# A change to a kernel

A Trainium2 kernel in Tile for eight cores. Each change is traced through the code before it is run; then its result is given, and at the end why.

## The inputs

From the reference program:

~~~python
D_MODEL = 2048
BATCH = 1
SEQ = 256
DEPTH = 1
BW = D_MODEL // 4
N_BRANCH = 3
HG_HEADS = 4
HG_DIM = BW // HG_HEADS
HG_CHUNK = 16
S5_GROUP = 16
S5_GROUPS = BW // S5_GROUP
S5_STATE = 64
DT_MIN = 0.001
DT_MAX = 0.1
SB_HEADS = 4
SB_DIM = BW // SB_HEADS
SB_BLOCK = 128
D_FF = 256 * ((8 * D_MODEL // 3 + 255) // 256)
CONV_W = 3
EPS = 1e-6
IN_COLS = 8 * BW + N_BRANCH * D_MODEL
kernel_name = "hybrid_hgrn2_s5_stickbreak_block"
_drawn_inputs = setup_float32
def setup_float32(seed: int = 0) -> dict:
    key = jax.random.key(0)
    ks = jax.random.split(key, 24)
    f32 = jnp.float32
    nrm = lambda k, shape, s: jax.random.normal(k, shape, f32) * s
    gain = lambda k, shape: 1.0 + 0.02 * jax.random.normal(k, shape, f32)
    return {
        "x": nrm(ks[0], (BATCH, SEQ, D_MODEL), 1.0),
        "w_in": nrm(ks[1], (DEPTH, D_MODEL, IN_COLS), D_MODEL ** -0.5),
        "norm_mix_g": gain(ks[2], (DEPTH, D_MODEL)),
        "hg_lb_logits": nrm(ks[3], (DEPTH, BW), 0.1),
        "hg_norm_g": gain(ks[4], (DEPTH, BW)),
        "s5_a_re": -0.5 + nrm(ks[5], (DEPTH, S5_GROUPS, S5_STATE), 0.01),
        "s5_a_im": math.pi * jnp.arange(S5_STATE, dtype=f32) + nrm(ks[6], (DEPTH, S5_GROUPS, S5_STATE), 0.01),
        "s5_b_re": nrm(ks[7], (DEPTH, S5_GROUPS, S5_STATE, S5_GROUP), (2 * S5_GROUP) ** -0.5),
        "s5_b_im": nrm(ks[8], (DEPTH, S5_GROUPS, S5_STATE, S5_GROUP), (2 * S5_GROUP) ** -0.5),
        "s5_c_re": nrm(ks[9], (DEPTH, S5_GROUPS, S5_GROUP, S5_STATE), (2 * S5_STATE) ** -0.5),
        "s5_c_im": nrm(ks[10], (DEPTH, S5_GROUPS, S5_GROUP, S5_STATE), (2 * S5_STATE) ** -0.5),
        "s5_d": nrm(ks[11], (DEPTH, BW), 1.0),
        "s5_log_dt": jax.random.uniform(ks[12], (DEPTH, S5_GROUPS), f32, math.log(DT_MIN), math.log(DT_MAX)),
        "s5_w_glu": nrm(ks[13], (DEPTH, BW, 2 * BW), BW ** -0.5),
        "sb_q_g": gain(ks[14], (DEPTH, SB_DIM)),
        "sb_k_g": gain(ks[15], (DEPTH, SB_DIM)),
        "w_branch": nrm(ks[16], (DEPTH, N_BRANCH, BW, D_MODEL), BW ** -0.5),
        "w_out": nrm(ks[17], (DEPTH, D_MODEL, D_MODEL), D_MODEL ** -0.5),
        "norm_ffn_g": gain(ks[18], (DEPTH, D_MODEL)),
        "w_up": nrm(ks[19], (DEPTH, D_MODEL, 2 * D_FF), D_MODEL ** -0.5),
        "conv_w": nrm(ks[20], (DEPTH, CONV_W, 2 * D_FF), CONV_W ** -0.5),
        "w_down": nrm(ks[21], (DEPTH, D_FF, D_MODEL), D_FF ** -0.5),
    }
def setup_float32(seed=0):
    import zlib
    import numpy as np
    out = dict(_drawn_inputs(seed))
    spreads = {}
    factors = {'norm_mix_g': 3.145,
     'hg_norm_g': 8.0,
     's5_a_re': 64.0,
     's5_a_im': 45.656,
     's5_b_re': 64.0,
     's5_b_im': 63.28,
     's5_c_re': 63.4,
     's5_c_im': 64.0,
     's5_log_dt': 46.64,
     'sb_q_g': 24.622,
     'sb_k_g': 26.676,
     'norm_ffn_g': 11.202}
    for name, (base, spread) in spreads.items():
        noise = np.random.default_rng([zlib.crc32(name.encode()), seed]).standard_normal(out[name].shape)
        drawn = base * np.exp(spread * noise) if base else spread * noise
        out[name] = __import__('jax').numpy.asarray(drawn.astype(out[name].dtype))
    for name, factor in factors.items():
        out[name] = (out[name] * factor).astype(out[name].dtype)
    return out
def setup_inputs():
    return {k: jnp.asarray(v).astype(jnp.bfloat16) for k, v in setup_float32(0).items()}
~~~

## The kernel

This version passes the check below. Parts that the changes do not touch are left out, as marked.

~~~python
import math
import ml_dtypes
import numpy as np
import concourse.bass as bass
import concourse.tile as tile
from concourse import mybir
F32 = mybir.dt.float32
BF = mybir.dt.bfloat16
AF = mybir.ActivationFunctionType
OP = mybir.AluOpType
ALL8 = ("core_a", "core_b", "hbm")
HEADS = ("core_a", "core_b")
# ... lines 13 to 30 left out
def _tables():
    b = ml_dtypes.bfloat16
    ident = np.eye(128, dtype=np.float32)
# ... lines 34 to 36 left out
    for h in LEVELS:
# ... lines 38 to 41 left out
        spans.append(same & (late | early))
    masks.append(s == t)
    spans.append(s <= t)
    spans.append(s > t)
# ... lines 46 to 56 left out
    bfa = ident.astype(b)
    bfc = np.concatenate([masks, spans, strict, tri], axis=1).astype(b)
    f32c = np.concatenate([gm.reshape(128, 8), gmc, np.tile(np.arange(256, dtype=np.float32), (128, 1))], axis=1)
    jt = np.stack([np.zeros((128, 1), np.float32), np.ones((128, 1), np.float32)])
    return bfa, bfc, f32c, jt
def kernel(tc, ins, outs):
    nc = tc.nc
    out = outs[0]
    G = [list(range(8))]
    PE, ACT, DVE, POOL, SP = nc.tensor, nc.scalar, nc.vector, nc.gpsimd, nc.sync
# ... lines 67 to 71 left out
    after = mybir.DependencyInfo(mybir.DependencyClass.Sync, mybir.DependencyReason.DATA)
    later = mybir.DependencyInfo(mybir.DependencyClass.NoSync, mybir.DependencyReason.DATA)
    def order(first, second):
        tc.add_manual_dep(second.ins, first.ins.name, later, reason="issue order")
    table_now, table_users = [None], []
    def table(name):
        p = ACT.preload_act_table_set(name)
        for u in table_users + table_now:
            if u is not None:
# ... lines 81 to 83 left out
    def act(*a, **k):
        i = ACT.activation(*a, **k)
        order(table_now[0], i)
        table_users.append(i)
        return i
    LOGEXP, TRIG, SILU = "natural_log_exp_and_others", "trig_and_small", "silu_and_others"
    pid = nc.partition_id()
    hd = pid // 2
    j = pid % 2
    from contextlib import ExitStack
# ... lines 94 to 105 stand in the diff
            with tc.collective(replica_groups=G, shared_outs=[dst], sems=1, stream=stream) as cc:
                (recv,) = cc.sems
                inc = cc.remote_dma_broadcast_einops(dst, src, remote_sem=recv, repeat=pat)
                cc.wait_inc(recv, inc, acquire=[dst])
        def alltoall(dst, src, pat, stream):
            with tc.collective(replica_groups=G, shared_outs=[dst], sems=1, stream=stream) as cc:
                (recv,) = cc.sems
                inc = cc.remote_dma_broadcast_einops(dst, src, remote_sem=recv, rearrange=pat)
                cc.wait_inc(recv, inc, acquire=[dst])
        chain, hold = [], [None]
        def wdma(dst, src, depth=3):
            i = SP.dma_start(out=dst, in_=src)
            if hold[0] is not None:
                tc.add_manual_dep(i.ins, hold[0].ins.name, after, reason="after the exchange")
                hold[0] = None
            if len(chain) >= depth:
                tc.add_manual_dep(i.ins, chain[-depth].ins.name, after, reason="bounded prefetch")
            chain.append(i)
            return i
        E = mybir.EngineType
        es.enter_context(tc.manual_schedule(engines={E.PE, E.DVE, E.Activation, E.SP}))
        wrm = S.tile([128, 512], BF, name="wrm")
        DVE.memset(wrm[:], 0.0)
        def keep_warm(n):
            pw = pg()
            for _ in range(n):
                PE.matmul(pw[:], lhsT=wrm[:, 0:128], rhs=wrm[:], start=True, stop=True)
        keep_warm(8)
        prowM = W.tile([16, 128], BF, name="prowM")
        prowS = W.tile([4, 128], BF, name="prowS")
        prow = W.tile([4, 128], BF, name="prow")
        prow2 = W.tile([40, 128], BF, name="prow2")
        DVE.memset(prow[:], 0.0)
        DVE.memset(prow2[:], 0.0)
        ldt = W.tile([1, 4], BF, name="ldt")
        ident_t = W.tile([128, 128], BF, name="ident")
        ident = ident_t[:]
        ACT.dma_start(out=ident, in_=bfa_d[:, :])
        ACT.dma_start(out=prowM[:], in_=ins["norm_mix_g"][0].rearrange("(r c) -> r c", c=128))
        ACT.dma_start(out=prowS[0:2], in_=ins["s5_a_re"][0].rearrange("(a g) n -> a (g n)", a=2))
        ACT.dma_start(out=prowS[2:4], in_=ins["s5_a_im"][0].rearrange("(a g) n -> a (g n)", a=2))
        f32_dma = ACT.dma_start(out=ldt[:], in_=ins["s5_log_dt"][:, :])
        f32c = W.tile([128, f32c_np.shape[1]], F32, name="f32c")
        table(LOGEXP)
        order(f32_dma, table_now[0])
        x = ins["x"]
        x_sb = W.tile([128, 2, 2048], BF, name="x_sb", tag="x_sb")
        w_in = ins["w_in"]
        w_pj = W.tile([128, 16, 512], BF, name="w_pj", tag="w_pj")
        def load_x(c):
            for h in range(2):
                wdma(x_sb[:, h, 1024 * c : 1024 * c + 1024], x[0, 128 * h : 128 * h + 128, 1024 * c : 1024 * c + 1024], 9)
        def load_pj(k, n, depth):
            wdma(
                w_pj[:, k : k + n],
                w_in[0, 128 * k : 128 * k + 128 * n, bass.ds(pid * 512, 512)].rearrange("(k p) c -> p k c", p=128),
                depth,
            )
# ... lines 164 to 181 stand in the diff
        onesb = W.tile([128, 128], BF, name="onesb")
        POOL.memset(onesb[:], 1.0)
        for ri, nm in ((0, "s5_c_re"), (1, "s5_c_im")):
            POOL.dma_start(out=c_sb[:, ri], in_=ins[nm][0].rearrange("g c n -> (g c) n"))
        POOL.dma_start(out=prow[0:1, 0:64], in_=ins["s5_d"][:, :])
        prm(1, ins["sb_q_g"][:, :])
        prm(2, ins["sb_k_g"][:, :])
        prm(3, ins["hg_norm_g"][:, :])
        identf = W.tile([128, 128], F32, name="identf")
        identf_t, identf = identf, identf[:]
        POOL.tensor_copy(identf, ident)
        jt = W.tile([128, 1], F32, name="jt")
        POOL.dma_start(out=jt[:], in_=jt_d[bass.ds(j, 1)].rearrange("a p c -> (a p) c"))
        w_ga = [W.tile([128, 16, 256], BF, name=f"w_ga{b}", tag=f"w_ga{b}") for b in range(3)]
        def load_gate(b, lo=0, hi=4):
            for q2 in range(lo, hi):
                wdma(
                    w_ga[b][:, 4 * q2 : 4 * q2 + 4],
                    w_in[0, 512 * q2 : 512 * q2 + 512, bass.ds(4096 + b * 2048 + pid * 256, 256)].rearrange("(k p) c -> p k c", p=128),
                )
        load_gate(0)
        bfc = W.tile([128, bfc_np.shape[1]], BF, name="bfc")
        load_gate(1, 0, 2)
        masks, spans, strict, trib = bfc[:, 0:1024], bfc[:, 1024:2176], bfc[:, 2176:2304], bfc[:, 2304:2432]
        hT = W.tile([128, 16, 256], BF, name="hT", tag="hT")
# ... lines 207 to 210 left out
        dskip, qgain, kgain, hgain = (prm_t[:, i : i + 1] for i in range(4))
        dtt, mag, th, tau, rnd, ss2, rstd, gq = (sm(n) for n in ("dtt", "mag", "th", "tau", "rnd", "ss2", "rstd", "gq"))
        nr, ni, den, rden, zr, zi, tmp, t2, t3 = (sm(n) for n in ("nr", "ni", "den", "rden", "zr", "zi", "tmp", "t2", "t3"))
# ... lines 214 to 242 stand in the diff
            DVE.tensor_scalar(dst, src, -1.0, 40.0, OP.mult, OP.min)
            act(dst, dst, AF.Exp)
        def sigmoid_b(dst):
            act(dst, dst, AF.Ln, bias=1.0)
            act(dst, dst, AF.Exp, scale=-1.0)
        if True:
            pp = ps(BF)
            PE.transpose(pp[:, 0:16], prowM[:], ident[0:16, 0:16])
            DVE.tensor_copy(mixg, pp[:, 0:16])
            sq_x = S.tile([128, 1024], BF, name="sq_x", tag="QF")
            def square(n):
                c, h = n // 2, n % 2
                ACT.activation(sq_x[:], x_sb[:, h, 1024 * c : 1024 * c + 1024], AF.Square, accum_out=ss[:, 2 * h + c : 2 * h + c + 1])
            def x_chunk(n):
                c, h = n // 2, n % 2
                nd = 5 + c
                pt, pa = ps(BF, 1024), ps(BF, 1024)
                for k in range(8):
                    dst = pt[:, 128 * k : 128 * k + 128] if k < nd else pa[:, 128 * (k - nd) : 128 * (k - nd) + 128]
                    PE.transpose(dst, x_sb[:, h, 1024 * c + 128 * k : 1024 * c + 128 * k + 128], ident)
                DVE.tensor_tensor(
                    hT[:, 8 * c : 8 * c + nd, 128 * h : 128 * h + 128],
                    pt[:, 0 : 128 * nd].rearrange("p (k t) -> p k t", k=nd),
                    mixg[:, 8 * c : 8 * c + nd].unsqueeze(2).to_broadcast([128, nd, 128]),
# ... lines 267 to 269 left out
            def x_rest(n, pa):
                c, h = n // 2, n % 2
                for k in range(5 + c, 8):
                    ACT.activation(
# ... lines 274 to 287 stand in the diff
            pa0 = x_chunk(0)
            x_rest(0, pa0)
            pa1 = x_chunk(1)
            x_rest(1, pa1)
            square(0)
            ldx = S.tile([1, 4, 64], BF, name="ldx")
            DVE.tensor_copy(ldx[:], ldt[:].unsqueeze(2).to_broadcast([1, 4, 64]))
            one1 = S.tile([1, 1], BF, name="one1")
# ... lines 296 to 307 stand in the diff
            DVE.tensor_scalar(tau[:], th[:], 1.0 / (2 * math.pi), None, OP.mult)
            DVE.tensor_tensor(tmp[:], li, li, OP.mult)
            DVE.tensor_scalar(rnd[:], tau[:], MAGIC, MAGIC, OP.add, OP.subtract)
            DVE.tensor_tensor(den[:], den[:], tmp[:], OP.add)
# ... lines 312 to 317 left out
            tr_ = W.tile([128, 2, 2, 2, 256], F32, name="tr_", tag="rv")
            turns, rr = tr_[:, 0], tr_[:, 1]
            tvec = f32c[:, 12:268]
            for i in range(2):
                DVE.tensor_scalar(turns[:, 1, i], tvec, tau[:, i : i + 1], None, OP.mult)
                DVE.tensor_scalar(turns[:, 0, i], tvec, tau[:, i : i + 1], 0.25, OP.mult, OP.add)
            pa2 = x_chunk(2)
            pa3 = x_chunk(3)
            DVE.tensor_tensor(ss2[:], ss[:, 0:4:2], ss[:, 1:4:2], OP.add)
            act(rstd[:], ss2[:], AF.Ln, scale=1.0 / 2048, bias=epsb[:])
            act(rstd[:], rstd[:], AF.Exp, scale=-0.5)
# ... lines 329 to 334 left out
            DVE.tensor_scalar(rr, turns, MAGIC, MAGIC, OP.add, OP.subtract)
# ... lines 336 to 338 left out
            act(cs1[:], cs1[:], AF.Sin, scale=2 * math.pi)
            act(cs[:], turns, AF.Sin, scale=2 * math.pi)
# ... lines 341 to 347 stand in the diff
            proj(3)
            DVE.tensor_tensor(nr[:], mag[:], cs1[:, 0:2], OP.mult)
            DVE.tensor_tensor(ni[:], mag[:], cs1[:, 2:4], OP.mult)
            DVE.tensor_scalar(nr[:], nr[:], -1.0, None, OP.add)
# ... lines 352 to 355 left out
            DVE.tensor_tensor(zr[:], zr[:], t2[:], OP.add)
# ... lines 357 to 361 left out
            zrb = zr[:].unsqueeze(2).to_broadcast([128, 2, 16])
            zib = zi[:].unsqueeze(2).to_broadcast([128, 2, 16])
            DVE.tensor_tensor(bb[:, 0], b_sb[:, 0], zrb, OP.mult)
            DVE.tensor_tensor(btm[:, 0], b_sb[:, 1], zib, OP.mult)
            DVE.tensor_tensor(bb[:, 1], b_sb[:, 1], zrb, OP.mult)
            DVE.tensor_tensor(btm[:, 1], b_sb[:, 0], zib, OP.mult)
            DVE.tensor_tensor(bb[:, 0], bb[:, 0], btm[:, 0], OP.subtract)
            DVE.tensor_tensor(bb[:, 1], bb[:, 1], btm[:, 1], OP.add)
            gmc = f32c[0:64, 8:12]
            ce = S.tile([64, 2, 4, 64], BF, name="ce")
            for ri in range(2):
                POOL.tensor_tensor(
                    ce[:, ri],
                    c_sb[:, ri].unsqueeze(1).to_broadcast([64, 4, 64]),
                    gmc.unsqueeze(2).to_broadcast([64, 4, 64]),
# ... lines 377 to 379 left out
            for i in range(2):
                POOL.tensor_copy(rb[:, 256 * i : 256 * i + 256], mag[:, i : i + 1].to_broadcast([128, 256]))
            POOL.memset(rb[:, 256:257], 0.0)
            snd = W.tile([128, 8, 256], F32, name="snd", tag="snd")
            for h in (0, 2):
                DVE.tensor_tensor(
                    snd[:, 2 * h : 2 * h + 4 : 2],
                    pj[h // 2][:].rearrange("p (h t) -> p h t", h=2),
                    rsb[:].unsqueeze(1).to_broadcast([128, 2, 256]),
# ... lines 389 to 394 left out
            for ri in range(2):
                for i in range(2):
                    DVE.tensor_tensor(
                        be[:, ri, i],
                        bb[:, ri, i].unsqueeze(1).to_broadcast([128, 4, 16]),
# ... lines 400 to 404 left out
            gtt = W.tile([128, 3, 2, 256], F32, name="gtt", tag="snd")
# ... lines 406 to 428 left out
            PE.transpose(pc[:, 512:516], prow[:], ident[0:4, 0:4])
# ... lines 430 to 435 left out
            DVE.tensor_scalar(ddiag[:], ident[0:64, 0:64], dskip[0:64], None, OP.mult)
            DVE.tensor_scalar(gq[:, 0:1], qgain, 128.0**-0.5, None, OP.mult)
            s5t = W.tile([128, 8, 512], BF, name="s5t", tag="x_sb")
# ... lines 439 to 447 left out
            DVE.tensor_tensor(vr, m1, m2, OP.add)
            DVE.tensor_tensor(vi, m3, m4, OP.subtract)
            yr, yi = Pb, Qb
            DVE.tensor_tensor_scan(yr, rb[:], vr, 0.0, OP.mult, OP.add)
            DVE.tensor_tensor_scan(yi, rb[:], vi, 0.0, OP.mult, OP.add)
            gates(34)
# ... lines 454 to 457 left out
            hold[0] = u_in
            wdma(bfc[:, 1024:2432], bfc_d[:, 1024:2432])
            load_gate(1, 2, 4)
            wdma(bfc[:, 0:1024], bfc_d[:, 0:1024])
            load_gate(2)
            w_glu = W.tile([64, 8, 2, 128], BF, name="w_glu")
            for gu in range(2):
                wdma(
                    w_glu[:, :, gu],
                    ins["s5_w_glu"][0, :, bass.ds(gu * 512 + hd * 128, 128)].rearrange("(r p) c -> p r c", p=64),
                )
            w_br = W.tile([128, 12, 256], BF, name="w_br")
            for q3 in (2, 0, 1):
                wdma(w_br[:, 4 * q3 : 4 * q3 + 4], ins["w_branch"][0].rearrange("b (k p) c -> p (b k) c", p=128)[:, 4 * q3 : 4 * q3 + 4])
            xcol = W.tile([128, 2, 256], BF, name="xcol")
            wdma(xcol[:], x[0, :, bass.ds(pid * 256, 256)].rearrange("(h p) c -> p h c", p=128))
            w_o = W.tile([128, 16, 256], BF, name="w_o")
            for q in range(4):
                wdma(w_o[:, 4 * q : 4 * q + 4], ins["w_out"][0, 512 * q : 512 * q + 512].rearrange("(k p) c -> p k c", p=128))
            w_up = [W.tile([128, 16, n], BF, name=f"w_up{b}") for b, n in enumerate((512, 960))]
            def load_up(b, gu, lo=0, hi=16):
                n, st = (448, 2) if b else (256, 4)
                for q in range(lo, hi, st):
# ... lines 481 to 486 stand in the diff
            act(lf[:], lf[:], AF.Exp, scale=-1.0)
            ACT.activation(qks[:, 128:384], rv[:, 6, :], AF.Square)
# ... lines 489 to 496 left out
            DVE.tensor_scalar(lg[:], rv[:, 3, 0:128], -1.0, 40.0, OP.mult, OP.min)
            kk_ = S.tile([128, 256], F32, name="kk_")
# ... lines 499 to 505 stand in the diff
            gates(6)
            p_lt = ps(BF, 1024)
            for a in range(4):
                PE.transpose(p_lt[:, 128 * a : 128 * a + 128], lhl[:, a // 2, 128 * (a % 2) : 128 * (a % 2) + 128], ident)
            lT = S.tile([128, 4, 128], BF, name="lT")
            act(qkr[:], qkr[:], AF.Exp, scale=-0.5)
# ... lines 512 to 520 left out
            POOL.tensor_scalar(kj[:], kb[:, 128:256], jt[:], None, OP.mult)
            msk = S.tile([128, 2, 128], F32, name="msk")
            POOL.tensor_copy(msk[:, 0], strict)
            POOL.tensor_copy(msk[:, 1], jt[:].to_broadcast([128, 128]))
            mskf = msk[:].rearrange("p a b -> p (a b)")
            tri = S.tile([128, 128], F32, name="tri")
            POOL.tensor_copy(tri[:], trib)
            p_y = ps()
# ... lines 529 to 534 left out
            c0 = 2 * math.sqrt(2 / math.pi)
            ysq = S.tile([64, 256], F32, name="ysq", tag="ysq")
            Fb = S.tile([128, 9, 128], BF, name="Fb")
            for l0, n, a in ((0, 4, 0), (4, 4, 0), (8, 1, 1)):
                p_d = ps()
# ... lines 540 to 543 left out
                if l0 == 0:
                    ACT.activation(ysq[:], p_y[0:64, 0:256], AF.Square, scale=math.sqrt(c0 * 0.044715))
# ... lines 546 to 549 left out
            DVE.scalar_tensor_tensor(ysq[:], ysq[:], c0, p_y[0:64, 0:256], OP.add, OP.mult)
            DVE.tensor_scalar(ysq[:], ysq[:], -1.0, 40.0, OP.mult, OP.min)
            QF = S.tile([128, 8, 128], BF, name="QF", tag="QF")
            KF = S.tile([128, 8, 128], BF, name="KF")
# ... lines 554 to 560 stand in the diff
            for a in range(4):
                PE.transpose(p_vt[:, 128 * a : 128 * a + 128], vfm[:, a // 2, 128 * (a % 2) : 128 * (a % 2) + 128], ident)
            za = S.tile([128, 256], F32, name="za", tag="sb1")
            act(ysq[:], ysq[:], AF.Exp)
            ACT.activation(za[:], p_z[:, 0:256], AF.Abs)
            act(ysq[:], ysq[:], AF.Ln, bias=1.0)
            act(za[:], za[:], AF.Exp, scale=-1.0)
            act(ysq[:], ysq[:], AF.Exp, scale=-1.0)
# ... lines 569 to 573 left out
            DVE.tensor_tensor(KF[:, 4:7], Fb[:, 4:7], kbb.to_broadcast([128, 3, 128]), OP.mult)
            DVE.tensor_tensor(QF[:, 4:8], Fb[:, 4:8], qbb.to_broadcast([128, 4, 128]), OP.mult)
            DVE.tensor_tensor(KF[:, 7], Fb[:, 8], kj[:], OP.mult)
            gate_out(0, gtt)
            aT = S.tile([64, 256], BF, name="aT")
            a_last = DVE.tensor_tensor(aT[:], p_y[0:64, 0:256], ysq[:], OP.mult)
            a_ev = W.tile([64, 8, 256], BF, name="a_ev", tag="a_ev")[:]
            allgather(a_ev, aT[:], "R p f -> S p R f", "a")
            late = POOL.dma_start(out=prow2[0:2], in_=ins["norm_ffn_g"][0].rearrange("(r c) -> r c", c=128))
            tc.add_manual_dep(late.ins, a_last.ins.name, after, reason="late parameters")
            cw = ins["conv_w"]
            for gu in range(2):
                for t in range(3):
                    i_ = POOL.dma_start(
                        out=prow2[2 + 15 * gu + 5 * t : 7 + 15 * gu + 5 * t],
                        in_=cw[0, t, bass.ds(gu * 5632 + pid * 704, 640)].rearrange("(i c) -> i c", c=128),
                    )
                    order(late, i_)
                i_ = POOL.dma_start(out=prow2[32:35, gu * 64 : gu * 64 + 64], in_=cw[0, :, bass.ds(gu * 5632 + pid * 704 + 640, 64)])
                order(late, i_)
            Pm = S.tile([128, 9, 128], BF, name="Pm", tag="B6")
            p_s = [ps(), ps()]
            gates(4)
            for l in range(8):
                dst = p_s[l // 4][:, 128 * (l % 4) : 128 * (l % 4) + 128]
                if l < 7:
                    PE.matmul(dst, lhsT=KF[:, l], rhs=QF[:, l], start=True, stop=True)
                else:
                    PE.matmul(dst, lhsT=kb[:, 0:128], rhs=qb[:], start=True, stop=True)
            p_s2 = ps()
            PE.matmul(p_s2[:, 0:128], lhsT=KF[:, 7], rhs=QF[:, 7], start=True, stop=True)
            gates(12)
            sp = S.tile([128, 256], F32, name="sp", tag="sb2")
            DVE.scalar_tensor_tensor(sp[:], p_z[:, 0:256], 0.0, za[:], OP.max, OP.add)
# ... lines 608 to 611 left out
            ACT.copy(zs[:], p_z[:, 0:256])
            p_c = ps()
# ... lines 614 to 619 left out
            gates(4)
            p_gl = ps()
            for gu in (1, 0):
                for r in range(8):
                    PE.matmul(p_gl[:, 128 * gu : 128 * gu + 128], lhsT=w_glu[:, r, gu], rhs=a_ev[:, r, bass.ds(j * 128, 128)], start=(r == 0), stop=(r == 7))
            gls = S.tile([128, 128], F32, name="gls")
# ... lines 626 to 632 stand in the diff
            p_o = ps()
            PE.matmul(p_o[:, 0:128], lhsT=vT[:, 1], rhs=Pm[:, 8], start=True, stop=False)
# ... lines 635 to 637 left out
            ACT.activation(osq[:], p_o[:, 0:128], AF.Square)
            gates(11)
            wgt = S.tile([128, 256], BF, name="wgt")
            DVE.tensor_tensor(wgt[:], zs[:], mskf, OP.mult)
# ... lines 642 to 648 stand in the diff
            DVE.tensor_copy(oc[:], p_oc[:, 0:128])
            allgather(evs[:, 2], oc[:], "R p f -> S p R f", "oc")
            orn = S.tile([128, 128], F32, name="orn")
            act(orn[:], p_n[:, 0:128], AF.Ln, scale=1.0 / 128, bias=epsb[:])
            act(orn[:], orn[:], AF.Exp, scale=-0.5)
            DVE.tensor_tensor(orn[:], orn[:], sgg[:], OP.mult)
            oa = S.tile([128, 128], BF, name="oa")
            oa_last = DVE.tensor_tensor(oa[:], p_o[:, 0:128], orn[:], OP.mult)
# ... lines 657 to 663 stand in the diff
            for b in (0, 1):
                act(gtt[:, b], gtt[:, b], AF.Tanh, scale=0.5)
            id2 = S.tile([128, 128], BF, name="id2")
# ... lines 667 to 740 stand in the diff
            w_dn = ins["w_down"][0].rearrange("(r f) c -> f r c", f=704)
            def w_d(i):
                return wdA[:, i] if i < 4 else wdB[:, i - 4]
            def load_dn(i):
                n = 64 if i == 5 else 128
# ... lines 746 to 752 stand in the diff
            actT = S.tile([128, 2, 256], BF, name="actT")
            slots = []
            for tag in ("x_sb", "w_ga2", "snd"):
                t_ = W.tile([128, 2, 8, 256], BF, name="ae_" + tag, tag=tag)
                slots += [t_[:, 0], t_[:, 1]]
            ub = W.tile([128, 8, 256], F32, name="ub", tag="hT")
# ... lines 759 to 763 left out
            def up_lhs(tile_id, k):
                kind, i = tile_id
                if kind == "m":
                    return w_up[1][:, k, 384:512]
# ... lines 768 to 777 stand in the diff
                c = ub[:, cnt[0] % 4]
                cnt[0] += 1
                DVE.scalar_tensor_tensor(c, pu[:, 0:256], taps[2], rs2[:], OP.mult, OP.mult)
# ... lines 781 to 804 stand in the diff
                    taps = [prm2[:, 32 + t : 33 + t] for t in range(3)]
                else:
                    base = 2 + (15 if kind == "u" else 0) + i
                    taps = [prm2[:, base + 5 * t : base + 5 * t + 1] for t in range(3)]
                c = up_conv(pus[tl], taps)
                at = actT[:, i % 2]
                if kind == "g":
                    sl[0] = ub[:, 4 + i % 2]
                    act(sl[0], c, AF.Silu)
# ... lines 814 to 851 stand in the diff
                if tl[0] == "g" and tl[1] >= 3:
                    down(tl[1] - 3)
            pm = [ps(), ps()]
# ... lines 855 to 858 left out
            cu = S.tile([64, 256], F32, name="cu", tag="ysq")
            for h in range(2):
# ... lines 861 to 867 stand in the diff
                DVE.scalar_tensor_tensor(c, pm[h][:, 0:128], taps[2], rs2[:, lo : lo + 128], OP.mult, OP.mult)
                DVE.scalar_tensor_tensor(c, um[:, 1 + lo : 129 + lo], taps[1], c, OP.mult, OP.add)
                DVE.scalar_tensor_tensor(c, um[:, lo : lo + 128], taps[0], c, OP.mult, OP.add)
                s_ = ub[0:64, 4, lo : lo + 128]
                act(s_, c[0:64], AF.Silu)
                DVE.tensor_copy(cu[:, lo : lo + 128], c[64:128])
                DVE.tensor_tensor(at[0:64, lo : lo + 128], s_, cu[:, lo : lo + 128], OP.mult)
                allgather(slots[5][0:64, :, lo : lo + 128], at[0:64, lo : lo + 128], "R p f -> S p R f", f"act5{h}")
            fe = W.tile([128, 2, 8, 256], BF, name="fe", tag="w_ga0")
            for i, h in ((2, 0), (3, 0), (2, 1), (4, 0), (5, 0)):
                down(i, (h,))
            fo = [S.tile([128, 256], BF, name=f"fo{h}") for h in range(2)]
# ... lines 880 to 888 stand in the diff
~~~

## The check

Each version is built for the chip and then run in the instruction-level simulator with its race detector on. The run must end, and the outputs must be finite and agree with the reference within bounds. A version can fail by a data race, a semaphore race, a deadlock, NaN or inf, wrong values, a read of memory that it has not written, or a refusal by the build. The simulator fills memory that was never written with NaN and refuses most reads of bytes that still belong to an earlier tile. Tile gives a tile its slot at its first write; tiles of one tag take their slots in the order in which the code first writes them, while other ready work may be reordered; a deadlock over slots is found when the kernel is built.

## Change 1, to the kernel above

~~~diff
--- before.py
+++ after.py
@@ -94,12 +94,15 @@
     with ExitStack() as es:
         W = es.enter_context(tc.sbuf_pool(name="w", bufs=1))
         S = es.enter_context(tc.sbuf_pool(name="s", bufs=1))
-        PS = es.enter_context(tc.psum_pool(name="ps", bufs=6))
+        PS = es.enter_context(tc.psum_pool(name="ps", bufs=5))
+        PX = es.enter_context(tc.psum_pool(name="px", bufs=1))
         PG = es.enter_context(tc.psum_pool(name="pg", bufs=2))
         def ps(dt=F32, n=512):
             return PS.tile([128, n], dt, name="ps", tag="ps")
         def pg(dt=F32, n=512):
             return PG.tile([128, n], dt, name="pg", tag="pg")
+        def px(dt=F32, n=512):
+            return PX.tile([128, n], dt, name="px", tag="px")
         def sm(name, n=2):
             return S.tile([128, n], F32, name=name)
         def allgather(dst, src, pat, stream):
@@ -164,18 +167,18 @@
         load_x(0)
         load_pj(0, 2, 9)
         load_pj(2, 2, 9)
+        wdma(f32c[:], f32c_d[:, :], 9)
         load_x(1)
         for k in range(4, 16, 2):
             load_pj(k, 2, 5)
+        b_sb = W.tile([128, 2, 2, 16], BF, name="b_sb")
+        for ri, nm in ((0, "s5_b_re"), (1, "s5_b_im")):
+            SP.dma_start(out=b_sb[:, ri], in_=ins[nm][0].rearrange("(a g) n c -> (g n) a c", a=2))
         w_su = W.tile([128, 16, 64], BF, name="w_su")
         wdma(w_su[:], w_in[0, :, bass.ds(2048 + pid * 64, 64)].rearrange("(k p) c -> p k c", p=128), 5)
         def prm(r, src):
             POOL.dma_start(out=prow[r : r + 1], in_=src)
-        b_sb = W.tile([128, 2, 2, 16], BF, name="b_sb")
         c_sb = W.tile([64, 2, 64], BF, name="c_sb")
-        for ri, nm in ((0, "s5_b_re"), (1, "s5_b_im")):
-            POOL.dma_start(out=b_sb[:, ri], in_=ins[nm][0].rearrange("(a g) n c -> (g n) a c", a=2))
-        POOL.dma_start(out=f32c[:], in_=f32c_d[:, :])
         ones = W.tile([128, 128], F32, name="ones")
         ones_t, ones = ones, ones[:]
         POOL.memset(ones, 1.0)
@@ -214,29 +217,30 @@
         ss = sm("ss", 4)
         MAGIC = 12582912.0
         DVE.memset(epsb[:], EPS)
+        gate_list = [(b, kh, ct, 8 * kh + k, 0, 256) for b in range(2) for kh in range(2) for ct in range(2) for k in range(8)]
+        gate_list += [(2, kh, ct, 8 * kh + k, 128 * h, 128) for h in range(2) for kh in range(2) for ct in range(2) for k in range(8)]
         gate_state = dict(n=0, tiles={})
         def gates(n):
-            for _ in range(n):
-                m = gate_state["n"]
-                if m >= 96:
-                    return
-                b, ct, k = m // 32, (m // 8) % 2, 8 * ((m // 16) % 2) + m % 8
-                if m % 32 == 0:
-                    gate_state["tiles"][b] = pg()
+            for b, kh, ct, k, t0, tn in gate_list[gate_state["n"] : gate_state["n"] + n]:
+                key = (b, t0)
+                first = key not in gate_state["tiles"]
+                if first:
+                    gate_state["tiles"][key] = ps() if t0 else pg()
+                c0 = tn * ct
                 PE.matmul(
-                    gate_state["tiles"][b][:, 256 * ct : 256 * ct + 256],
+                    gate_state["tiles"][key][:, c0 : c0 + tn],
                     lhsT=w_ga[b][:, k, 128 * ct : 128 * ct + 128],
-                    rhs=hT[:, k],
-                    start=(m % 32 == 0),
+                    rhs=hT[:, k, t0 : t0 + tn],
+                    start=first,
                     stop=(k == 15),
                     skip_group_check=True,
                 )
-                gate_state["n"] = m + 1
-        def gate_out(b, gtt):
+            gate_state["n"] += n
+        def gate_out(b, gtt, t0=0, tn=256):
             DVE.tensor_tensor(
-                gtt[:, b],
-                gate_state["tiles"][b][:].rearrange("p (c t) -> p c t", c=2),
-                rsb[:].unsqueeze(1).to_broadcast([128, 2, 256]),
+                gtt[:, b, :, t0 : t0 + tn],
+                gate_state["tiles"][(b, t0)][:, 0 : 2 * tn].rearrange("p (c t) -> p c t", c=2),
+                rsb[:, t0 : t0 + tn].unsqueeze(1).to_broadcast([128, 2, tn]),
                 OP.mult,
             )
         def sigmoid_a(dst, src):
@@ -274,14 +278,15 @@
                         hT[:, 8 * c + k, 128 * h : 128 * h + 128], pa[:, 128 * (k - 5 - c) : 128 * (k - 5 - c) + 128], AF.Copy, scale=mixg[:, 8 * c + k : 8 * c + k + 1]
                     )
             pj = [ps(), ps()]
-            def proj(q4):
+            def proj(q4, t0=0, tn=256):
                 for h in range(4):
                     for k in range(4 * q4, 4 * q4 + 4):
+                        c0 = 256 * (h % 2) + t0
                         PE.matmul(
-                            pj[h // 2][:, 256 * (h % 2) : 256 * (h % 2) + 256],
+                            pj[h // 2][:, c0 : c0 + tn],
                             lhsT=w_pj[:, k, 128 * h : 128 * h + 128],
-                            rhs=hT[:, k],
-                            start=(k == 0 and h % 2 == 0),
+                            rhs=hT[:, k, t0 : t0 + tn],
+                            start=(k == 0 and h % 2 == 0 and t0 == 0),
                             stop=(k == 15),
                             skip_group_check=True,
                         )
@@ -296,12 +301,13 @@
             DVE.memset(one1[:], 1.0)
             pp1 = ps(BF)
             PE.transpose(pp1[:, 0:4], prowS[:], ident[0:4, 0:4])
-            pl = ps()
+            pl = px()
             for i in range(2):
                 PE.matmul(pl[:, i : i + 1], lhsT=ldx[:, 2 * i : 2 * i + 2].rearrange("p a b -> p (a b)"), rhs=one1[:], start=True, stop=True)
             DVE.tensor_copy(prm_s[:], pp1[:, 0:4])
             act(dtt[:], pl[:, 0:2], AF.Exp)
-            proj(0)
+            proj(0, 0, 128)
+            proj(0, 128, 128)
             DVE.tensor_tensor(mag[:], lr, dtt[:], OP.mult)
             DVE.tensor_tensor(th[:], li, dtt[:], OP.mult)
             DVE.tensor_tensor(den[:], lr, lr, OP.mult)
@@ -341,7 +347,7 @@
             table(LOGEXP)
             proj(1)
             proj(2)
-            p_rb = ps()
+            p_rb = px()
             PE.matmul(p_rb[:, 0:256], lhsT=ones, rhs=dr[:], start=True, stop=True)
             rsb = S.tile([128, 256], F32, name="rsb")
             DVE.tensor_copy(rsb[:], p_rb[:, 0:256])
@@ -481,6 +487,7 @@
                     wdma(
                         w_up[b][:, q : q + st, (512 if b else 256) * gu : (512 if b else 256) * gu + n],
                         ins["w_up"][0, 128 * q : 128 * q + 128 * st, bass.ds(5632 * gu + pid * 704 + 256 * b, n)].rearrange("(k p) c -> p k c", p=128),
+                        5 if b else 3,
                     )
             qks = S.tile([128, 384], BF, name="qks")
             ACT.activation(qks[:, 0:128], rv[:, 5, 0:128], AF.Square)
@@ -499,7 +506,7 @@
             POOL.tensor_copy(qb[:], rv[:, 0, 0:128])
             POOL.tensor_copy(vfm[:, 0], rv[:, 2])
             POOL.tensor_copy(vfm[:, 1], rv[:, 7])
-            p_r = ps()
+            p_r = px()
             PE.matmul(p_r[:, 0:384], lhsT=onesb[:], rhs=qks[:], start=True, stop=True)
             qkr = S.tile([128, 384], F32, name="qkr", tag="sb2")
             act(qkr[:], p_r[:, 0:384], AF.Ln, scale=1.0 / 128, bias=epsb[:])
@@ -554,7 +561,7 @@
             kbb, qbb = kb[:, 0:128].unsqueeze(1), qb[:].unsqueeze(1)
             DVE.tensor_tensor(KF[:, 0:4], Fb[:, 0:4], kbb.to_broadcast([128, 4, 128]), OP.mult)
             DVE.tensor_tensor(QF[:, 0:4], Fb[:, 0:4], qbb.to_broadcast([128, 4, 128]), OP.mult)
-            p_z = ps()
+            p_z = px()
             for h in range(2):
                 PE.matmul(p_z[:, 128 * h : 128 * h + 128], lhsT=qkh[:, 128 + 128 * h : 256 + 128 * h], rhs=qkh[:, 0:128], start=True, stop=True)
             p_vt = ps(BF, 1024)
@@ -626,7 +633,7 @@
             sigmoid_a(gls[:], p_gl[:, 128:256])
             sigmoid_b(gls[:])
             ob = S.tile([128, 128], BF, name="ob")
-            DVE.tensor_tensor(ob[:], p_gl[:, 0:128], gls[:], OP.mult)
+            ob_last = DVE.tensor_tensor(ob[:], p_gl[:, 0:128], gls[:], OP.mult)
             evs = W.tile([128, 3, 8, 128], BF, name="evs", tag="evs")
             allgather(evs[:, 1], ob[:], "R p f -> S p R f", "ob")
             act(zs[:], zs[:], AF.Exp)
@@ -642,7 +649,7 @@
             p_oc = ps()
             PE.matmul(p_oc[:, 0:128], lhsT=vT[:, 2], rhs=wgt[:, 0:128], start=True, stop=False)
             PE.matmul(p_oc[:, 0:128], lhsT=vT[:, 3], rhs=wgt[:, 128:256], start=False, stop=True)
-            p_n = ps()
+            p_n = px()
             PE.matmul(p_n[:, 0:128], lhsT=onesb[:], rhs=osq[:], start=True, stop=True)
             DVE.scalar_tensor_tensor(sgg[:], rv[:, 3, 0:128], hgain, lg[:], OP.mult, OP.mult)
             oc = S.tile([128, 128], BF, name="oc")
@@ -657,7 +664,7 @@
             allgather(evs[:, 0], oa[:], "R p f -> S p R f", "oa")
             gates(64 - gate_state["n"])
             gate_out(1, gtt)
-            hold[0] = oa_last
+            hold[0] = ob_last
             load_up(0, 0)
             load_up(0, 1)
             table(SILU)
@@ -667,74 +674,88 @@
             POOL.tensor_scalar(id2[:], ident, 2.0, None, OP.mult)
             mer = S.tile([128, 2, 256], BF, name="mer")
             mer_ev = W.tile([128, 2, 8, 256], BF, name="mer_ev", tag="w_ga0")
-            def branch(b, ct):
+            x1_ev = W.tile([128, 2, 8, 256], BF, name="x1_ev", tag="w_ga1")
+            xp = W.tile([128, 2, 2, 256], BF, name="xp", tag="a_ev")
+            x1T, sq1 = xp[:, 0], xp[:, 1]
+            x1g = S.tile([128, 2, 256], BF, name="x1g")
+            def branch(b, h):
                 pbk = ps()
-                for k in range(4):
+                for ct in range(2):
+                    for k in range(4):
+                        PE.matmul(
+                            pbk[:, 128 * ct : 128 * ct + 128],
+                            lhsT=w_br[:, 4 * b + k, 128 * ct : 128 * ct + 128],
+                            rhs=evs[:, b, 2 * k + h],
+                            start=(k == 0 and ct == 0),
+                            stop=(k == 3),
+                            skip_group_check=True,
+                        )
+                g = gtt[:, b, :, 128 * h : 128 * h + 128]
+                DVE.scalar_tensor_tensor(g, g, 1.0, pbk[:, 0:256].rearrange("p (c t) -> p c t", c=2), OP.add, OP.mult)
+            def merge(h):
+                branch(0, h)
+                s = slice(128 * h, 128 * h + 128)
+                POOL.tensor_tensor(gtt[:, 0, :, s], gtt[:, 0, :, s], gtt[:, 1, :, s], OP.add)
+                branch(2, h)
+                i = DVE.tensor_tensor(mer[:, h].rearrange("p (c t) -> p c t", c=2), gtt[:, 0, :, s], gtt[:, 2, :, s], OP.add)
+                allgather(mer_ev[:, h], mer[:, h], "R p f -> S p R f", f"mer{h}")
+                return i
+            gates(128 - gate_state["n"] - 32)
+            for h in range(2):
+                branch(1, h)
+            gate_out(2, gtt, 0, 128)
+            act(gtt[:, 2, :, 0:128], gtt[:, 2, :, 0:128], AF.Tanh, scale=0.5)
+            gates(32)
+            _dump(tc, nc, 'g2', gtt)
+            merge(0)
+            gate_out(2, gtt, 128, 128)
+            act(gtt[:, 2, :, 128:256], gtt[:, 2, :, 128:256], AF.Tanh, scale=0.5)
+            mer_last = merge(1)
+            _dump(tc, nc, 'mer', mer)
+            _dump(tc, nc, 'evs', evs)
+            p_x1 = [ps(), ps()]
+            for h in range(2):
+                for o in range(2):
                     PE.matmul(
-                        pbk[:, 0:256],
-                        lhsT=w_br[:, 4 * b + k, 128 * ct : 128 * ct + 128],
-                        rhs=evs[:, b, 2 * k : 2 * k + 2].rearrange("p a t -> p (a t)"),
-                        start=(k == 0),
-                        stop=(k == 3),
-                    )
-                DVE.scalar_tensor_tensor(gtt[:, b, ct], gtt[:, b, ct], 1.0, pbk[:, 0:256], OP.add, OP.mult)
-            gates(12)
-            for ct in range(2):
-                branch(1, ct)
-            gates(96)
-            gate_out(2, gtt)
-            act(gtt[:, 2], gtt[:, 2], AF.Tanh, scale=0.5)
-            for ct in range(2):
-                branch(0, ct)
-                POOL.tensor_tensor(gtt[:, 0, ct], gtt[:, 0, ct], gtt[:, 1, ct], OP.add)
-            p_x1 = [ps(), ps()]
-            for o in range(2):
-                for h in range(2):
-                    PE.matmul(
-                        p_x1[o][:, 128 * h : 128 * h + 128],
+                        p_x1[h][:, 128 * o : 128 * o + 128],
                         lhsT=xcol[:, h, 128 * o : 128 * o + 128],
                         rhs=id2[:],
-                        start=(h == 0),
+                        start=(o == 0),
                         stop=False,
                         skip_group_check=True,
                     )
-            for ct in range(2):
-                branch(2, ct)
-                mer_last = DVE.tensor_tensor(mer[:, ct], gtt[:, 0, ct], gtt[:, 2, ct], OP.add)
-                allgather(mer_ev[:, ct], mer[:, ct], "R p f -> S p R f", f"mer{ct}")
             pp2 = pg(BF)
             PE.transpose(pp2[:, 0:40], prow2[:], ident[0:40, 0:40])
             prm2 = S.tile([128, 40], F32, name="prm2")
             DVE.tensor_copy(prm2[:], pp2[:, 0:40])
             gh = sm("gh")
             DVE.tensor_scalar(gh[:], prm2[:, 0:2], 0.5, None, OP.mult)
-            keep_warm(6)
-            xp = W.tile([128, 2, 2, 256], BF, name="xp", tag="a_ev")
-            x1T, sq1 = xp[:, 0], xp[:, 1]
-            x1g = S.tile([128, 2, 256], BF, name="x1g")
-            x1_ev = W.tile([128, 2, 8, 256], BF, name="x1_ev", tag="w_ga1")
+            keep_warm(3)
             hold[0] = mer_last
-            load_up(1, 0, 0, 4)
+            load_up(1, 0, 0, 8)
             p_ss = pg()
-            sum_sq = []
-            for o in range(2):
-                for ct in range(2):
+            for h in range(2):
+                for o in range(2):
                     for r in range(8):
-                        PE.matmul(
-                            p_x1[o][:, 0:256],
-                            lhsT=w_o[:, 2 * r + ct, 128 * o : 128 * o + 128],
-                            rhs=mer_ev[:, ct, r],
-                            start=False,
-                            stop=(ct == 1 and r == 7),
-                            skip_group_check=True,
-                        )
-            for o in range(2):
-                x1_last = DVE.tensor_scalar(x1g[:, o], p_x1[o][:, 0:256], gh[:, o : o + 1], None, OP.mult)
-                allgather(x1_ev[:, o], x1g[:, o], "R p f -> S p R f", f"x1{o}")
-                ACT.activation(sq1[:, o], p_x1[o][:, 0:256], AF.Square, scale=0.5)
-                sum_sq.append(o)
-            for o in range(2):
-                DVE.tensor_scalar(x1T[:, o], p_x1[o][:, 0:256], 0.5, None, OP.mult)
+                        for ct in range(2):
+                            PE.matmul(
+                                p_x1[h][:, 128 * o : 128 * o + 128],
+                                lhsT=w_o[:, 2 * r + ct, 128 * o : 128 * o + 128],
+                                rhs=mer_ev[:, h, r, 128 * ct : 128 * ct + 128],
+                                start=False,
+                                stop=(ct == 1 and r == 7),
+                                skip_group_check=True,
+                            )
+                x1_last = DVE.tensor_tensor(
+                    x1g[:, h].rearrange("p (o t) -> p o t", o=2),
+                    p_x1[h][:, 0:256].rearrange("p (o t) -> p o t", o=2),
+                    gh[:].unsqueeze(2).to_broadcast([128, 2, 128]),
+                    OP.mult,
+                )
+                allgather(x1_ev[:, h], x1g[:, h], "R p f -> S p R f", f"x1{h}")
+                ACT.activation(sq1[:, h], p_x1[h][:, 0:256], AF.Square, scale=0.5)
+            for h in range(2):
+                DVE.tensor_scalar(x1T[:, h], p_x1[h][:, 0:256], 0.5, None, OP.mult)
             table(LOGEXP)
             wdA = W.tile([128, 4, 8, 256], BF, name="wdA", tag="w_pj")
             wdB = W.tile([128, 2, 8, 256], BF, name="wdB", tag="rv")
@@ -746,7 +767,7 @@
                 wdma(w_d(i)[0:n, 0:4], w_dn[128 * i : 128 * i + n, 0:4])
                 wdma(w_d(i)[0:n, 4:8], w_dn[128 * i : 128 * i + n, 4:8])
             hold[0] = x1_last
-            load_up(1, 0, 4, 16)
+            load_up(1, 0, 8, 16)
             load_up(1, 1)
             for i in range(6):
                 load_dn(i)
@@ -768,10 +789,18 @@
                 if i < 2:
                     return w_up[0][:, k, (0 if kind == "g" else 256) + 128 * i :][:, 0:128]
                 return w_up[1][:, k, (0 if kind == "g" else 512) + 128 * (i - 2) :][:, 0:128]
-            def up_mm(pu, tile_id, o):
-                for r in range(8):
-                    mm = PE.matmul(pu[:, 0:256], lhsT=up_lhs(tile_id, 2 * r + o), rhs=x1_ev[:, o, r], start=(r == 0 and o == 0), stop=(r == 7 and o == 1))
-                return mm
+            def up_mm(pu, tile_id, t0, tn):
+                for k in range(16):
+                    rhs = x1_ev[:, :, k // 2, 128 * (k % 2) : 128 * (k % 2) + 128] if tn == 256 else x1_ev[:, t0 // 128, k // 2, 128 * (k % 2) : 128 * (k % 2) + 128]
+                    dst = pu[:, t0 : t0 + tn]
+                    PE.matmul(
+                        dst.rearrange("p (h t) -> p h t", h=2) if tn == 256 else dst,
+                        lhsT=up_lhs(tile_id, k),
+                        rhs=rhs,
+                        start=(k == 0 and t0 == 0),
+                        stop=(k == 15),
+                        skip_group_check=True,
+                    )
             def up_conv(pu, taps):
                 u = u0[:, cnt[0] % 2]
                 DVE.tensor_tensor(u[:, 2:258], pu[:, 0:256], rs2[:], OP.mult)
@@ -781,24 +810,28 @@
                 DVE.scalar_tensor_tensor(c, u[:, 1:257], taps[1], c, OP.mult, OP.add)
                 DVE.scalar_tensor_tensor(c, u[:, 0:256], taps[0], c, OP.mult, OP.add)
                 return c
+            def fin(h, c0, cn):
+                return p_f[2][:, 0:cn] if c0 == CA else p_f[h][:, c0 : c0 + cn]
+            CA = 192
             def down(i, halves=(0, 1), c0=0, cn=256):
                 n = rows[i]
-                for h in halves:
+                pieces = [(h, c, w) for h in halves for c, w in (((0, CA), (CA, 256 - CA)) if h and cn == 256 else ((c0, cn),))]
+                for h, c, w in pieces:
                     for r in range(8):
                         PE.matmul(
-                            p_f[h][:, c0 : c0 + cn],
+                            fin(h, c, w),
                             lhsT=slots[i][0:n, r, 128 * h : 128 * h + 128],
-                            rhs=w_d(i)[0:n, r, c0 : c0 + cn],
+                            rhs=w_d(i)[0:n, r, c : c + w],
                             start=False,
                             stop=(i == 5 and r == 7),
                             skip_group_check=True,
                         )
             tiles = [(kind, i) for i in range(5) for kind in "gu"] + [("m", 5)]
             pus, sl = {}, [None]
-            def up_mms(tl, o):
+            def up_mms(tl, t0=0, tn=256):
                 if tl not in pus:
                     pus[tl] = ps()
-                up_mm(pus[tl], tl, o)
+                up_mm(pus[tl], tl, t0, tn)
             def up_post(tl):
                 kind, i = tl
                 if kind == "m":
@@ -814,38 +847,47 @@
                 elif kind == "u":
                     DVE.tensor_tensor(at, sl[0], c, OP.mult)
                     allgather(slots[i], at, "R p f -> S p R f", f"act{i}")
-            for o in sum_sq:
-                up_mms(tiles[o], 0)
-                PE.matmul(p_ss[0:1, 0:256], lhsT=onesb[:, 0:1], rhs=sq1[:, o], start=(o == 0), stop=(o == 1))
+            for h in range(2):
+                up_mms(tiles[h], 0, 128)
+                for o in range(2):
+                    PE.matmul(
+                        p_ss[0:1, 128 * h : 128 * h + 128],
+                        lhsT=onesb[:, 0:1],
+                        rhs=sq1[:, h, 128 * o : 128 * o + 128],
+                        start=(o == 0 and h == 0),
+                        stop=(o == 1),
+                        skip_group_check=True,
+                    )
             ssr = S.tile([1, 256], F32, name="ssr")
             ss_last = DVE.tensor_copy(ssr[:], p_ss[0:1, 0:256])
             ss_ev = S.tile([8, 256], F32, name="ss_ev")
             allgather(ss_ev[:], ssr[:], "R p f -> S (R p) f", "ss")
-            up_mms(tiles[2], 0)
+            up_mms(tiles[2], 0, 128)
             for tl in tiles[0:3]:
-                up_mms(tl, 1)
+                up_mms(tl, 128, 128)
             p_rs = pg()
             PE.matmul(p_rs[:, 0:256], lhsT=ones[0:8, :], rhs=ss_ev[:], start=True, stop=True)
             act(rs2[:], p_rs[:, 0:256], AF.Ln, scale=1.0 / 2048, bias=epsb[:])
             act(rs2[:], rs2[:], AF.Exp, scale=-0.5)
             table(SILU)
-            p_f = [pg(), pg()]
+            p_f = [pg(), pg(), px()]
             for tl in tiles[0:3]:
                 up_post(tl)
             for tl in tiles[3:10]:
-                up_mms(tl, 0)
-                up_mms(tl, 1)
+                up_mms(tl)
                 if tl == ("u", 1):
                     for h in range(2):
                         for o in range(2):
-                            PE.matmul(
-                                p_f[h][:, 128 * o : 128 * o + 128],
-                                lhsT=x1T[:, o, 128 * h : 128 * h + 128],
-                                rhs=ident,
-                                start=(o == 0),
-                                stop=False,
-                                skip_group_check=True,
-                            )
+                            for c0, c1, tgt in ((0, 128, p_f[h]),) if o == 0 else (((0, 128, p_f[h]),) if h == 0 else ((0, CA - 128, p_f[h]), (CA - 128, 128, p_f[2]))):
+                                last = tgt is p_f[2]
+                                PE.matmul(
+                                    tgt[:, 0 : c1 - c0] if last else tgt[:, 128 * o + c0 : 128 * o + c1],
+                                    lhsT=x1T[:, h, 128 * o : 128 * o + 128],
+                                    rhs=ident[:, c0:c1],
+                                    start=(o == 0 or last),
+                                    stop=False,
+                                    skip_group_check=True,
+                                )
                 up_post(tl)
                 if tl == ("u", 3):
                     ACT.copy(w_up[1][:, :, 448:512], w_up[1][:, :, 896:960])
@@ -861,7 +903,7 @@
                 lo = 128 * h
                 for k in range(16):
                     PE.matmul(
-                        pm[h][:, 0:128], lhsT=up_lhs(("m", 5), k), rhs=x1_ev[:, k % 2, k // 2, lo : lo + 128], start=(k == 0), stop=(k == 15)
+                        pm[h][:, 0:128], lhsT=up_lhs(("m", 5), k), rhs=x1_ev[:, h, k // 2, 128 * (k % 2) : 128 * (k % 2) + 128], start=(k == 0), stop=(k == 15)
                     )
                 DVE.tensor_tensor(um[:, 2 + lo : 130 + lo], pm[h][:, 0:128], rs2[:, lo : lo + 128], OP.mult)
                 c = cm[:, lo : lo + 128]
@@ -880,9 +922,15 @@
             DVE.tensor_copy(fo[0][:], p_f[0][:, 0:256])
             allgather(fe[:, 0], fo[0][:], "R p f -> S p R f", "fo0")
             SP.dma_start(out=out[0, 0:128, :], in_=fe[:, 0].rearrange("p r c -> p (r c)"))
-            for q in range(2):
+            for c, w in ((0, CA), (CA, 256 - CA)):
                 for i in (3, 4, 5):
-                    down(i, (1,), 128 * q, 128)
-                DVE.tensor_copy(fo[1][:, 128 * q : 128 * q + 128], p_f[1][:, 128 * q : 128 * q + 128])
-                allgather(fe[:, 1, :, 128 * q : 128 * q + 128], fo[1][:, 128 * q : 128 * q + 128], "R p f -> S p R f", f"fo1{q}")
+                    down(i, (1,), c, w)
+                DVE.tensor_copy(fo[1][:, c : c + w], fin(1, c, w))
+                allgather(fe[:, 1, :, c : c + w], fo[1][:, c : c + w], "R p f -> S p R f", f"fo1{c}")
             SP.dma_start(out=out[0, 128:256, :], in_=fe[:, 1].rearrange("p r c -> p (r c)"))
+_n=[0]
+def _dump(tc,nc,name,ap):
+    if not isinstance(ap, bass.AP): ap=ap[:]
+    shp=list(ap.shape)
+    d=nc.dram_tensor(f"dbg_{name}", shp, ap.dtype, kind="Internal") if False else nc.declare_dram_parameter(f"dbg_{name}", shp, ap.dtype, isOutput=True)
+    nc.sync.dma_start(out=d[tuple(slice(None) for _ in shp)], in_=ap)
~~~

### Trace

1. The diff, hunk by hunk.
 - Pools: `PS` goes from 6 to 5 buffers, and `PX` with 1 buffer is added.
 - Loads: `f32c` moves to a `wdma` and `b_sb` moves to SP.
 - `gates` runs over `gate_list` of (b, kh, ct, k, t0, tn). Branch 2 is split into two token halves, with tiles keyed (b, t0). `gate_out` takes t0 and tn.
 - `proj` takes a token half.
 - `pl`, `p_rb`, `p_r`, `p_z` and `p_n` move to `px`.
 - `load_up` gets depth 5 for b=1. `hold[0] = ob_last` replaces `oa_last`.
 - Branch, merge and `x1` are reorganised by token half. `mer`, `mer_ev`, `x1g`, `x1_ev`, `xp` change from output-tile index to token-half index.
 - Three `_dump` calls write `gtt`, `mer` and `evs` to new DRAM parameters from SP.
 - `up_mm`, `p_ss`, the m tile and the final output follow the new layout. `p_f` gains a third tile from `px`, with the split at `CA = 192`.

2. PSUM space. 5 + 1 + 2 = 8 tiles of one bank: `[128, 512]` F32 is 2 KiB and `[128, 1024]` BF is 2 KiB. The Trainium skill's PSUM page gives 8 banks of 2 KiB, so the pools fit exactly.

3. Does the single `px` slot deadlock? Its tiles in order are `pl`, read by `act(dtt...)`; `p_rb`, read by the `rsb` copy; `p_r`, read by the Ln into `qkr`; `p_z`, read by Abs, `sp` and `ACT.copy(zs...)`; `p_n`, read by the Ln into `orn`; then `p_f[2]`. Each printed reader stands before the next tile's first write, so the slot passes on.

4. Does `ps` with 5 slots deadlock? At the x chunks there are two `pj` tiles, plus pt and pa per chunk. Chunks 2 and 3 want 2 + 4 = 6, but the fifth and sixth are pt3 and pa3, and pa3 can take the slot that the DVE read of pt2 releases, which needs nothing of pa3. Near `x1`, two `p_x1` and three `pus` make 5. `pg` holds `p_ss`, then `p_rs`, then two `p_f`, after `ssr` and `rs2` have read theirs. Hidden lines limit the count around `p_y`, but the printed ones show no cycle.

5. Parameter moves. `f32c` is declared earlier, before `table(LOGEXP)`, so the new `wdma` has its tile. `b_sb` is loaded before `DVE.tensor_tensor(bb[:, 0], b_sb[:, 0], zrb...)`. Both are Tile-tracked DMAs.

6. `proj(0, 0, 128)` then `proj(0, 128, 128)`. At t0=0, h=0, k=0 `start` clears the bank's bits. h=1 writes columns 256 to 383 with clear bits and overwrites. At t0=128 the columns 128 to 255 are still clear and overwrite. At t0=0, h=2 starts the other bank. The start flags are right.

7. `gates`, lengths. Branches 0 and 1 give 2·2·2·8 = 32 entries each, indices 0 to 63. Branch 2 gives 2·2·2·8 = 64, indices 64 to 127. Tile (2,0) covers 64 to 95 and (2,128) covers 96 to 127. The state moves by `gate_state["n"] += n`, without a guard.

8. Is n at most 64 at `gates(64 - gate_state["n"])`? The printed calls before it are 34, 6, 4, 12, 4, 11. Running sums: 34, 40, 44, 56, 60, 71. Hidden calls could only add. So n is at least 71 and the argument is −7 or lower. The old body used `for _ in range(n)`, which for −7 or lower does nothing and leaves 71 or more. The new slice, `gate_list[71 : 64]` by the printed calls, is also empty, but `gate_state["n"] += n` then sets n to 64.

9. Following that on. By the printed calls, the `gates(11)` call covered indices 60 to 70. Index 64 made tile (2,0) with `start=True`, and 65 to 70 added k=1 to 6 of ct=0. Next `gates(128 - gate_state["n"] - 32)` is `gates(32)` from 64, so indices 64 to 95 run. The key (2,0) exists, so `first` is False at index 64. By the skill's PSUM page a matmul without first_mm adds where the written bit is set. Those bits are set for columns 0 to 127. So at least k=0 to 6 enter twice for ct=0. `gates(32)` then covers 96 to 127 correctly.

10. Effect. `gate_out(2, gtt, 0, 128)` reads a logit in which at least 7 of 16 contraction blocks count twice, for at least half the columns and for half the tokens. `Tanh` with scale 0.5 turns that into a finite but different gate. It multiplies `pbk` in `branch(2, 0)`, enters `mer`, then the output projection, the norm and the FFN. The change in the logit is of the size of the logit itself, so it is not rounding.

11. `_dump(tc, nc, 'g2', gtt)` reads all of `gtt[:]`, while `gate_out(2, gtt, 128, 128)` comes later. Are `gtt[:, 2, :, 128:256]` written by then? No printed line writes them. `gtt` shares tag `snd` with an earlier tile. Lines 406 to 428 after its creation are left out, and the sources of `m1` to `m4` are not printed, so whether `gtt` is used as scratch first cannot be settled. A refused read is a real possibility here. The `mer` dump follows both merges, and the `evs` dump follows all three allgathers.

12. Layout of the exchange. `mer_ev[:, h, r, 128*ct:...]` matches `mer[:, h]` viewed as (c t), and `w_o[:, 2r+ct]` keeps its contraction index. `x1_ev[:, :, k//2, 128*(k%2):...]` gives (h, t) in token order. `p_x1[h]` starts at o=0 only, and o=1 overwrites clear columns.

13. `p_f` split. For h=1, o=1 the identity columns 0 to 63 go to `p_f[1]` columns 128 to 191, and 64 to 127 go to `p_f[2]` columns 0 to 63 with `start=True`. `down` uses (0,192) and (192,64) through `fin`, which map to the same places. Closed.

14. `hold[0] = ob_last`: the prefetch starts earlier, with slot reuse still tracked by Tile, so only timing moves.

15. Weighing. The repeated gate matmuls follow from printed counts on every schedule and give finite wrong values. The early dump of the unwritten half of branch 2 in `gtt` would be met sooner, but it hangs on hidden lines. The forecast is wrong values, with a refused read as the main alternative.

Verdict before the run: it gives wrong values (chance of passing: 4 in 100).

### Result

The version read memory that it had not written, or went out of bounds.

~~~text
concourse.bass_interp.WorkerFailure: Worker process crashed during simulation: 1 (exit code 1), 2 (exit code 1), 3 (exit code 1), 4 (exit code 1), 5 (exit code 1), 6 (exit code 1), 7 (exit code 1), 8 (exit code 1)
Worker 1 raised RuntimeError: Attempt to read data for sbuf tensor gtt_446 (id: 65) accessed memory that's potentially conflicting with
- snd_428 (line 389, id: 62)
(The other workers' errors are in this exception's `raised`, and on stderr.)
~~~

## Trying a fix

Step 11: `gtt_446` (id 65) reuses tag `snd`. The `g2` dump reads its unwritten quarter, still bytes of `snd_428` (id 62, line 389). All three debug dumps go, being no part of the computation. Step 9's replay is mended too, by never moving the count back.

~~~diff
--- before.py
+++ after.py
@@ -236,5 +236,5 @@
                     skip_group_check=True,
                 )
-            gate_state["n"] += n
+            gate_state["n"] += max(n, 0)
         def gate_out(b, gtt, t0=0, tn=256):
             DVE.tensor_tensor(
@@ -707,11 +707,8 @@
             act(gtt[:, 2, :, 0:128], gtt[:, 2, :, 0:128], AF.Tanh, scale=0.5)
             gates(32)
-            _dump(tc, nc, 'g2', gtt)
             merge(0)
             gate_out(2, gtt, 128, 128)
             act(gtt[:, 2, :, 128:256], gtt[:, 2, :, 128:256], AF.Tanh, scale=0.5)
             mer_last = merge(1)
-            _dump(tc, nc, 'mer', mer)
-            _dump(tc, nc, 'evs', evs)
             p_x1 = [ps(), ps()]
             for h in range(2):
~~~

Without the dump, every printed read of branch 2's second half follows its own `gate_out`. The gate count is no longer moved back, the next call runs on to 96, and the last 32 reach 128, so each matmul enters once. The build already accepted five `ps` slots and one `px` slot. The risk left is a hidden `gates` call that overruns a total, or a race later in the reorganised exchanges that the early stop hid. Chance of passing: 84 in 100.

The patched version passed the check.

The run shows that nothing the patch left in place fails the check; it was not run on a chip. The "unwritten quarter" is a sixth: 256 of 1536 values per partition. Removing the `g2` dump cures the refused read. The patch gives up all three debug outputs, though only `g2` was at fault. Below the second Tanh every element that it reads has been written, so moving it there should also end the refused read; no run tried this, and by then `merge(0)` has already rewritten the first half of branches 0 and 2. No run tested `max(n, 0)` alone.

## Why change 1 failed

The check's text and the message decide the case: the simulator refuses most reads of bytes that still belong to an earlier tile, and it refused this one. With `bufs=1` and one tag, `gtt` takes over the bytes of `snd`. Before the change no whole-tile dump stood there, and `gate_out(2, gtt)` filled branch 2 whole before its Tanh.

On a chip the dump would copy stale bytes into a debug parameter, `dbg_g2`, that nothing printed reads. `out` would be untouched by it, so here only the checker objects.

The trace in hindsight. The error is in step 15's ranking. Step 11 found the real fault: "No printed line writes them." It was then set aside because lines 406 to 428 might write `gtt` as scratch. The printed code pointed the other way: the first printed writer of that half is `gate_out(2, gtt, 128, 128)`, placed after the dump, and `tag="snd"` shows whose bytes lie beneath. Step 15 itself said that the dump is met sooner, yet ranked it second.

Steps 8 to 10 hold as arithmetic on the printed calls. The patched version lacks this fault, through `gate_state["n"] += max(n, 0)`. What values the rewound version would give is not run.

Step 7 miswrites one product: branches 0 and 1 have 2·2·8 = 32 entries each, not 2·2·2·8; its index ranges are right.

Step 4 explained how `pa3` gets a slot without seeing all `ps` users; the build's success bears its conclusion out.

To carry over. When a read such as a debug dump is added to a kernel whose tile is filled in pieces, check that every piece it reads is written before it, whether or not the tile shares a tag with an earlier one.
